# A change to a kernel

A Trainium2 kernel in raw Bass. Each change is traced through the code before it is run; then its result is given, and at the end why.

## The inputs

From the reference program:

~~~python
D_MODEL = 1024
BATCH = 1
SEQ = 512
DEPTH = 2
N_META = 16
NORM_EPS = 1e-6
SSM_D_INNER = 2 * D_MODEL
SSM_HEAD_DIM = 64
SSM_HEADS = SSM_D_INNER // SSM_HEAD_DIM
SSM_GROUPS = 4
SSM_HEADS_PER_GROUP = SSM_HEADS // SSM_GROUPS
SSM_STATE = 128
SSM_CONV = 4
SSM_CHUNK = 256
SSM_CONV_DIM = SSM_D_INNER + 2 * SSM_GROUPS * SSM_STATE
SSM_IN_DIM = SSM_D_INNER + SSM_CONV_DIM + SSM_HEADS
SB_HEAD_DIM = 64
SB_HEADS = D_MODEL // SB_HEAD_DIM
SB_WIDTH = SB_HEADS * SB_HEAD_DIM
SB_Q_BLOCK = 128
D_FF = 256 * ((8 * D_MODEL // 3 + 255) // 256)
FFN_CONV = 3
CHUNK = 64
LEFT_CHUNKS = 8
BAND = LEFT_CHUNKS + 1
ATTN_HEAD_DIM = 64
ATTN_HEADS = D_MODEL // ATTN_HEAD_DIM
MAX_REL = 256
DN_HEAD_DIM = 128
DN_HEADS = D_MODEL // DN_HEAD_DIM
DN_WIDTH = DN_HEADS * DN_HEAD_DIM
CONV_K = 4
D_FF_2 = 4 * D_MODEL
EPS = 1e-6
N_MIXERS = 2
N_ATTN_LAYERS = (DEPTH + 1) // 2
N_DN_LAYERS = DEPTH // 2
_drawn_inputs = setup_inputs
def setup_inputs(seed=0):
    out = dict(first_inputs(seed))
    for name, value in second_inputs(seed + 1).items():
        if name != "x":
            out[name + "_2"] = value
    return out
def setup_inputs(seed=0):
    import zlib
    import numpy as np
    out = dict(_drawn_inputs(seed))
    spreads = {}
    factors = {'kv_norm': 4.79,
     'sb_norm': 8.0,
     'ffn_norm': 2.884,
     'ffn_conv_b': 2.796,
     'attn_norm_2': 8.0,
     'attn_rel_bias_2': 4.111,
     'dn_norm_2': 3.619,
     'dn_head_norm_2': 6.276,
     'mlp_norm_2': 3.118,
     'final_norm_2': 2.872}
    for name, (base, spread) in spreads.items():
        noise = np.random.default_rng([zlib.crc32(name.encode()), seed]).standard_normal(out[name].shape)
        drawn = base * np.exp(spread * noise) if base else spread * noise
        out[name] = jnp.asarray(drawn.astype(out[name].dtype))
    for name, factor in factors.items():
        out[name] = (out[name] * factor).astype(out[name].dtype)
    return out
~~~

## The kernel

This version passes the check below. Parts that the changes do not touch are left out, as marked.

~~~python
from contextlib import ExitStack
import concourse.bass as bass
from concourse import mybir
F32 = mybir.dt.float32
F32R = mybir.dt.float32r
ACT = mybir.ActivationFunctionType
ALU = mybir.AluOpType
AX = mybir.AxisListType.X
P = 128
D = 1024
KT = D // P
META = 16
SEQ = 512
LA = META + SEQ
ROW = 576
# ... lines 16 to 41 left out
N_CONST = 11 * P + LA
# ... lines 43 to 66 left out
LBLK = [(128 * i, min(P, LA - 128 * i), LA - 128 * i) for i in range(5)]
LOFF = [0, 528, 928, 1200, 1344]
LT_IN = SEQ + 4
LPK = 1360
LBANK = [[(0, 0, 0, 256), (1, 0, 256, 272)], [(2, 0, 128, 400)], [(3, 0, 256, 272)],
         [(3, 272, 384, 144)], [(3, 416, 512, 16)]]
SBANK = [[(0, 0, 0, 416), (1, 400, 416, 112)], [(1, 0, 128, 400)], [(2, 0, 256, 272)],
         [(2, 272, 384, 144)], [(2, 416, 512, 16)]]
def build_program(nc, slabs, params, x_in, rel_in, consts_in, out):
    ctx = ExitStack()
    with ctx:
        sems = {}
        def S(name):
            if name not in sems:
                sems[name] = ctx.enter_context(nc.semaphore(name))
            return sems[name]
        cursor = [(nc.sbuf_base + 63) // 64 * 64]
        def place(name, shape, dt=F32, at=None):
            size = 4
            for n in shape[1:]:
                size *= n
            if at is None:
                at = cursor[0]
                cursor[0] += (size + 31) // 32 * 32
            return nc.alloc_sbuf_tensor_at(name, shape, dt, offset=at), at
# ... lines 92 to 99 stand in the diff
        A_SIZE = 2 * KT * ROW * 4
        w_raw, W0 = place("w_raw", [P, RING, D])
        w_low = sb("w_low", RING, D, dt=F32R, at=W0)
        w_high = sb("w_high", RING, D, dt=F32R)
        mh, M0 = padded("mid_hi", KT, F32R)
        ml, M1 = padded("mid_lo", KT, F32R)
        X, X0 = place("mix_x", [P, 16, LA])
        B, B0 = place("mix_b", [P, 5, D])
        z_t, _ = padded("z_t", XT, at=M0)
        bc_t = sb("bc_t", 8, LA, at=B0)
        hg_hi, _ = padded("hg_hi", XT, F32R, M0)
        hg_lo = sb("hg_lo", XT, LA, dt=F32R, at=X0)
        v_tmp, _ = padded("v_tmp", KT, at=M0)
        zd_t, _ = padded("zd_t", KT, at=M1)
        rstd = sb("rstd", LA)
        rvar, RVAR_AT = place("rvar", [P, LA])
        sqa, SQA_AT = place("sqa", [P, LA])
        sqb, SQB_AT = place("sqb", [P, LA])
        eps_col = sb("eps", 1)
        join_gain = sb("join_gain", KT)
        par = sb("par", N_PARAM)
        cst, CST_AT = place("consts", [P, N_CONST])
        ident = cst[:, 0:P]
        neg_ones = cst[:, P:2 * P]
        neg_tri = cst[:, 2 * P:3 * P]
        causal = cst[:, 3 * P:4 * P]
        levels = cst[:, 4 * P:11 * P].rearrange("p (k n) -> p k n", k=7)
        ones = cst[:, 11 * P:N_CONST]
# ... lines 128 to 132 left out
        C_SIZE = nc.sbuf_usable_end - C0
        ps = ctx.enter_context(nc.psum_tensor("ps", [P, 8, 512], F32))
        def scratch(prefix, start, size):
            at = [start]
            def take(name, *shape, dt=F32):
                at[0] = (at[0] + 31) // 32 * 32
                n = 4
                for s in shape:
                    n *= s
                at[0] += n
                assert at[0] <= start + size, (prefix, name, at[0] - start - size)
                return sb(prefix + name, *shape, dt=dt, at=at[0] - n)
            return take
# ... lines 146 to 161 left out
        def slab_hi(act, s, i=0):
            n = s + AHEAD
            act.wait_ge(S(f"w_loaded{n % RING}"), 16 * (n // RING + 1) + 16 * i)
            act.activation(w_high[:, n % RING, :], w_raw[:, n % RING, :], ACT.Copy).then_inc(S("w_hi"), 1)
        def slab_lo(dve, s, i=0):
            n = s + AHEAD
            dve.wait_ge(S("w_hi"), n + 1 + 4 * i)
            dve.tensor_tensor(w_low[:, n % RING, :], w_raw[:, n % RING, :],
                              w_high[:, n % RING, :].bitcast(F32), ALU.subtract).then_inc(S("w_lo"), 1)
# ... lines 171 to 220 left out
        def blocks_pe(pe, s, bank, hi, lo, b0, b1, k0, start, stop, T=LA):
# ... lines 222 to 258 left out
        def conv_taps(dve, name, j, i, width, wcol, conv0, T, skip=0):
            src, acc = pad[:, j % 2, :], cacc[:, j % 2, 0:T]
            off = 4 - width + skip
            dve.wait_ge(S("tile_taken"), taken(name, j, i))
            dve.tensor_scalar(acc, src[:, off:off + T], wcol(0), None, ALU.mult).then_inc(S("conv"), 1)
            for k in range(1, width):
                dve.wait_ge(S("conv"), conv0 + width * j + k + width * 4 * i)
                dve.scalar_tensor_tensor(acc, src[:, off + k:off + k + T], wcol(k), acc,
# ... lines 267 to 271 left out
        def split_hi(act, n, xi, kt, gain, T, gk=0):
            sem, v = after_residual(n, kt)
            act.wait_ge(sem, v)
            act.activation(xh[:, kt, 0:T], hv(kt, T), ACT.Copy, scale=gain_col(gain, gk + kt))\
               .then_inc(S("x_hi"), 1)
        def split_lo(dve, xi, kt, gain, T, gk=0):
            dve.wait_ge(S("x_hi"), KT * xi + kt + 1)
            dve.scalar_tensor_tensor(xl[:, kt, 0:T], hv(kt, T), gain_col(gain, gk + kt),
                                     xh[:, kt, 0:T].bitcast(F32), ALU.mult, ALU.subtract).then_inc(S("x_lo"), 1)
# ... lines 281 to 313 left out
        def residual_act(act, name, T, n=None, split=None, join=False, first=0):
            s0, kgs = SLAB0[name], KGS[name]
            for u in range(KT):
# ... lines 317 to 326 left out
                elif n == 9:
# ... lines 328 to 333 left out
                    act.activation(hv(u, T), hv(u, T), ACT.Copy, scale=col("final_norm_2", u)).then_inc(S("y_gain"), 1)
# ... lines 335 to 349 left out
        def stats_pe(pe, n, T):
# ... lines 351 to 353 left out
            for k, (c, m) in enumerate(halves(T)):
                mm = pe.matmul(ps[:, 4 + k, 0:m], ones[:, 0:P], sqa[:, c:c + m], start=True, stop=n < 9)
            if n == 9:
                pe.wait_ge(S("squares"), 8 * (stat_no(n) + 1))
                mm = pe.matmul(ps[:, 4, 0:T], ones[:, 0:P], square_of(KT - 1)[:, 0:T], start=False, stop=True)
# ... lines 359 to 371 left out
        def ffn_pe(pe, layer, n, xi):
            pair = 0
            T, TD = ffn_tokens(layer)
            for r, k in enumerate(FFN_ROUNDS):
                gemm(pe, f"ffn{layer}_up{r}", xh, xl, T, ready=(S("x_lo"), KT * xi) if r == 0 else None,
# ... lines 377 to 379 left out
        def ffn_dve(dve, layer, n, split):
# ... lines 381 to 384 left out
            for r, k in enumerate(FFN_ROUNDS):
# ... lines 386 to 389 left out
                def hid_lo(q, i):
                    dve.wait_ge(S("mid_hi"), mid0 + q + 1 + 2 * i)
                    dve.tensor_tensor(tile_of(ml, q + 2 * i, TD), t1[:, q, 0:TD], tile_of(mh, q + 2 * i, TD).bitcast(F32),
                                      ALU.subtract).then_inc(S("mid_lo"), 1)
# ... lines 394 to 414 left out
        def ffn_act(act, layer, n, n_next, split):
# ... lines 416 to 419 left out
            for r, k in enumerate(FFN_ROUNDS):
# ... lines 421 to 425 left out
                def body(j, i):
# ... lines 427 to 433 left out
                    else:
                        act.wait_ge(S("hidden"), g0 + q + 1 + 2 * i)
                        act.activation(tile_of(mh, q + 2 * i, TD), t1[:, q, 0:TD], ACT.Copy).then_inc(S("mid_hi"), 1)
# ... lines 437 to 439 left out
        def mlp_pe(pe, layer, n, xi):
            for r in range(MT // KT):
                gemm(pe, f"mlp{layer}_up{r}", xh, xl, SEQ, ready=(S("x_lo"), KT * xi) if r == 0 else None,
                     norm=n if r == 0 else None)
                gemm(pe, f"mlp{layer}_down{r}", mh, ml, SEQ, ready=(S("mid_lo"), MID0[f"mlp{layer}"] + KT * r))
        def mlp_dve(dve, layer, n, split):
            stats_dve(dve, n)
            for r in range(MT // KT):
                name = f"mlp{layer}_up{r}"
                mid0, u0 = MID0[f"mlp{layer}"] + KT * r, 32 * layer + KT * r
                def hid_lo(j, i):
                    dve.wait_ge(S("mid_hi"), mid0 + j + 1 + 4 * i)
                    dve.wait_ge(S("squared"), u0 + j + 1 + 4 * i)
                    dve.tensor_tensor(ml[:, bass.ds(j + 4 * i, 1), 0:SEQ].rearrange("p a t -> p (a t)"),
                                      t2[:, j % 2, 0:SEQ],
                                      mh[:, bass.ds(j + 4 * i, 1), 0:SEQ].rearrange("p a t -> p (a t)").bitcast(F32),
                                      ALU.subtract).then_inc(S("mid_lo"), 1)
# ... lines 457 to 546 left out
        take = scratch("ssd_", PAD_AT, nc.sbuf_usable_end - PAD_AT)
        dec = take("decay", 4, SEQ)
        cbm = take("cb", 2, SEQ)
        gsq1 = take("gsq1", LA)
        take = scratch("ssdc_", C0, C_SIZE)
        a_two = take("a_two", LA, dt=F32R)
        sel_r = take("sel", P, dt=F32R)
        later_r = take("later", P, dt=F32R)
        dt_in = take("dt_in", LA)
        ext = sb("ssdc_ext", SSM_HEADS, META, at=C0 + (LA + 2 * P) * 4)
        take = scratch("ssda_", A0, A_SIZE)
        x_tok = take("x_tok", 2, 5, 512)
        st_t = take("state", 2, 3, 512)
        pick2 = take("pick2", 2, P, dt=F32R)
        take = scratch("ssdb_", B0 + 8 * LA * 4, 5 * D * 4 - 8 * LA * 4)
        a_tok = take("a_tok", 5, SSM_HEADS)
        a_neg = take("a_neg", 4, SSM_HEADS)
        nega = take("nega", 1)
        pick_r = take("pick", SSM_HEADS, dt=F32R)
        w_tok = take("w_tok", 3, SSM_HEADS)
        e_tot = take("e_tot", 2, SSM_HEADS)
        cbx = take("cb_ext", GROUPS, META)
        cbc = take("cb_corner", GROUPS, META)
        into = sb("ssd_into", 2, LA - P, at=CST_AT + 4 * 4 * P)
        corner = sb("ssd_corner", SSM_HEADS, META, at=RVAR_AT)
# ... lines 572 to 579 left out
        CHUNK = ((0, P), (P, P), (2 * P, P), (3 * P, P + META))
# ... lines 581 to 589 left out
        def packed(i, t):
            return LOFF[i] + t - LBLK[i][0]
# ... lines 592 to 607 left out
        def ssd_pe(pe):
            gemm(pe, "dt", xh, xl, LA, ready=(S("x_lo"), 0), norm=0)
# ... lines 610 to 615 left out
            def rows_to_tokens():
                for g in range(GROUPS):
                    pe.matmul(ps[:, 6, 320 + META * g:336 + META * g], bc_t[:, g, 384:SEQ], bc_t[:, GROUPS + g, SEQ:LA],
                              start=True, stop=True)
                for g in range(GROUPS):
                    pe.matmul(ps[0:META, 6, 384 + META * g:400 + META * g], bc_t[:, g, SEQ:LA],
# ... lines 622 to 624 left out
                for i, (s0, n, _) in enumerate(LBLK):
                    pe.transpose(ps[0:n, 7, 32 * i:32 * i + 32], source_rows[:, s0:s0 + n], ident[R32, R32])
                pe.matmul(ps[:, 6, 160:256], ones[R32, 0:P], end_rows.rearrange("p c h -> p (c h)"), start=True, stop=True)
                mm = pe.matmul(ps[:, 5, :], ones[R32, 0:P], last_rows.rearrange("p h t -> p (h t)"), start=True, stop=True)
                mm.then_inc(S("ssd_rows_t"), 1)
            def bcast(hh):
# ... lines 631 to 633 left out
                pe.matmul(ps[:, b0, :], pick, a_two[:, 0:SEQ], start=True, stop=False, skip_group_check=True)
                mm = pe.matmul(ps[:, b0, :].rearrange("p (a t) -> p a t", a=4), sel_r[:],
                               later_r[:].rearrange("p (a t) -> p a t", a=1).to_broadcast((P, 4, P)),
                               start=False, stop=True, skip_group_check=True)
# ... lines 638 to 644 left out
            def prep(g, k):
# ... lines 646 to 648 left out
                if k == CB:
                    for s0, n, _ in LBLK[:4]:
                        mm = pe.matmul(ps[:, b, s0:s0 + P], bc_t[:, g, s0:s0 + P], bc_t[:, GROUPS + g, s0:s0 + P],
                                       start=True, stop=True)
                elif k == BT:
                    for c in range(3):
                        mm = pe.transpose(ps[:, b, P * c:P * c + P], bc_t[:, g, P * c:P * c + P], ident[:])
                elif k < U:
                    s0, n, _ = LBLK[k - X_T]
# ... lines 658 to 664 left out
            def y_pair(p):
# ... lines 666 to 672 left out
                for i in range(4):
                    for po, d, hh in both:
                        pe.matmul(ps[po:po + 64, Y_BANK, P * i:P * i + P], x_tok[:, g % 2, i, d:d + 64],
                                  dec[:, hh % 4, P * i:P * i + P], start=True, stop=True, skip_group_check=True)
                for po, d, hh in both:
                    pe.matmul(ps[po:po + 64, Y_BANK + 1, 0:META], x_tok[:, g % 2, 3, d:d + 64], ext[:, hh, :],
                              start=True, stop=False, skip_group_check=True)
                for po, d, hh in both:
                    pe.matmul(ps[po:po + 64, Y_BANK + 1, 0:META], x_tok[0:META, g % 2, 4, d:d + 64], corner[0:META, hh, :],
                              start=False, stop=True, skip_group_check=True)
                if p % 4 == 0:
                    pe.wait_ge(S("ssd_prep_taken"), PREPS * (g + 1))
                for c in range(3):
                    t0, n = CHUNK[c + 1]
                    mm = pe.matmul(ps[:, Y_BANK + 1, META + t0 - P:META + t0 - P + n], st_t[:, g % 2, c, f:f + P],
                                   bc_t[:, GROUPS + g, t0:t0 + n], start=True, stop=True, skip_group_check=True)
                mm.then_inc(S("ssd_y"), 1)
            def group_sum(g, b0):
                pe.wait_ge(S("ssd_gsq"), 7 * (g + 1))
                for k, (c, m) in enumerate(halves(LA)):
                    mm = pe.matmul(ps[:, b0 + k, 0:m], ones[:, 0:P], gsq[g % 2][:, c:c + m], start=True, stop=True)
# ... lines 694 to 760 left out
        def ssd_act(act):
# ... lines 762 to 778 left out
            def factors():
# ... lines 780 to 782 left out
                v = corner[0:META, :, :]
# ... lines 784 to 792 left out
            def pick_pair(p):
                op = act.activation(pick2[:, p % 2, :].rearrange("p (a n) -> p a n", a=2),
                                    pick_r[:, 2 * p:2 * p + 2].rearrange("p (a o) -> p a o", o=1).to_broadcast((P, 2, 64)),
                                    ACT.Copy)
# ... lines 797 to 813 left out
            def group_hi(g, f):
                t = 4 * g + f
                act.wait_ge(S("hg_full"), t + 1)
                act.activation(hg_hi[:, t, :], X[:, t, :], ACT.Copy).then_inc(S("hg_hi"), 1)
            def take_prep(g, k):
# ... lines 819 to 822 left out
                elif k == BT:
                    dst, src = bc_t[:, g, 0:3 * P], ps[:, b, 0:3 * P]
                elif k < U:
                    n = LBLK[k - X_T][1]
# ... lines 827 to 829 left out
                act.activation(dst, src, ACT.Copy).then_inc(S("ssd_prep_taken"), 1)
# ... lines 831 to 838 left out
            for j in range(XT):
                if j:
                    slab_hi(act, Z0 + j)
                if j == 2:
# ... lines 843 to 845 left out
                    for rows, k in ((R32, 0), (R_LO, SSM_HEADS), (R_NONE, 0)):
                        act.activation(pick_r[rows, :], ident[rows, k:k + SSM_HEADS], ACT.Copy)
                    act.activation(sel_r[:], ident, ACT.Copy).then_inc(S("ssd_split"), 1)
                if j == 7:
                    act.wait_ge(S("ssd_scan"), 1)
                    act.activation(a_two[R2, :], a_rows[R2, :], ACT.Copy)
# ... lines 852 to 904 left out
        def ssd_dve(dve):
# ... lines 906 to 919 left out
            def decay_rows():
# ... lines 921 to 926 left out
                for t0, n in CHUNK:
                    op = dve.tensor_tensor_scan(a_rows[R2, t0:t0 + n], ones[R2, 0:n], row_u[:, t0:t0 + n], 0.0,
                                                ALU.mult, ALU.add)
                op.then_inc(S("ssd_scan"), 1)
                dve.tensor_scalar(a_two[R_NONE, :], ones[R_NONE, 0:1].to_broadcast((P - 2 * SSM_HEADS, LA)), 0.0, None,
                                  ALU.mult)
                dve.tensor_scalar(ln_rows, dt_rows[R32, :], 1e-37, None, ALU.max)
                dve.tensor_scalar(later_r[:], causal, 1.0, BIG, ALU.subtract, ALU.mult).then_inc(S("ssd_split"), 1)
# ... lines 935 to 938 left out
                dve.tensor_tensor(last_rows, head.rearrange("p (h o) -> p h o", o=1).to_broadcast((SSM_HEADS, SSM_HEADS, META)),
                                  a_rows[R32, SEQ:LA].rearrange("p (o t) -> p o t", o=1)
                                  .to_broadcast((SSM_HEADS, SSM_HEADS, META)), ALU.mult).then_inc(S("ssd_scan"), 1)
            def source():
                dve.wait_ge(S("ssd_split"), 3)
                dve.tensor_tensor(source_rows, a_rows[R32, :], ln_rows, ALU.subtract)
                dve.tensor_tensor(a_two[R_LO, :], a_rows[R_LO, :], a_two[R_LO, :].bitcast(F32), ALU.subtract)\
                   .then_inc(S("ssd_split"), 1)
            def tokens():
                dve.wait_ge(S("ssd_rows_t"), 1)
                dve.tensor_copy(a_tok[:, 0:4, :].rearrange("p a b -> p (a b)"), ps[:, 7, 0:128])
                dve.tensor_copy(a_tok[0:META, 4, :], ps[0:META, 7, 128:160]).then_inc(S("ssd_tok"), 1)
                dve.tensor_copy(cbx[:].rearrange("p g t -> p (g t)"), ps[:, 6, 320:384])
                dve.tensor_copy(cbc[0:META, :, :].rearrange("p g t -> p (g t)"), ps[0:META, 6, 384:448])
                dve.tensor_copy(e_tot[:].rearrange("p c h -> p (c h)"), ps[:, 6, 192:256])
                dve.wait_ge(S("ssd_tok"), 1)
                dve.tensor_tensor(w_tok[:].rearrange("p c h -> p (c h)"), ps[:, 6, 160:256],
                                  a_tok[:, 0:3, :].rearrange("p c h -> p (c h)"), ALU.subtract)
                for t, n, i in ((ext, P, 3), (corner, META, 4)):
                    dve.tensor_tensor(t[0:n, :, :], ps[0:n, 5, :].rearrange("p (h t) -> p h t", h=SSM_HEADS),
                                      a_tok[0:n, i, :].rearrange("p (h o) -> p h o", o=1)
                                      .to_broadcast((n, SSM_HEADS, META)), ALU.subtract)
                dve.tensor_scalar(a_neg[:], a_tok[:, 0:4, :], -1.0, None, ALU.mult).then_inc(S("ssd_tok"), 1)
                dve.wait_ge(S("ssd_tok"), 2)
                dve.tensor_tensor(corner[0:META, :, :], corner[0:META, :, :],
                                  later_r[0:META, 0:META].bitcast(F32).rearrange("p (o t) -> p o t", o=1)
                                  .to_broadcast((META, SSM_HEADS, META)), ALU.add).then_inc(S("ssd_tok"), 1)
            def corners():
                dve.wait_ge(S("ssd_split"), 5)
                for t, cb, n in ((ext, cbx, P), (corner, cbc, META)):
                    for g in range(GROUPS):
                        v = t[0:n, HPG * g:HPG * g + HPG, :]
                        dve.tensor_tensor(v, v, cb[0:n, g, :].rearrange("p (o t) -> p o t", o=1)
                                          .to_broadcast((n, HPG, META)), ALU.mult)
# ... lines 973 to 989 left out
            def take_y(p):
# ... lines 991 to 995 left out
                dve.tensor_tensor(into[:, p % 2, :], ps[:, Y_BANK + 1, META:META + LA - P], into[:, p % 2, :], ALU.mult)\
# ... lines 997 to 1010 left out
            def group_lo(g, f):
                t = 4 * g + f
                dve.wait_ge(S("hg_hi"), t + 1)
                dve.tensor_tensor(hg_lo[:, t, :], X[:, t, :], hg_hi[:, t, :].bitcast(F32),
                                  ALU.subtract).then_inc(S("hg_lo"), 1)
# ... lines 1016 to 1071 left out
            for w in range(SSM_HEADS - FIRST_OUT, 4 * KT):
# ... lines 1073 to 1078 left out
                elif w == 19:
# ... lines 1080 to 1083 left out
                elif w == 20:
                    group_lo(last, 2)
                    group_lo(last, 3)
                elif w > 3 * KT:
# ... lines 1088 to 1113 left out
                more = g + 1 < GROUPS
                if more:
                    for c in range(3):
                        weigh(g + 1, c)
                for f in (1, 2, 3):
                    add_square(g, f)
            pool.wait_ge(S("ssd_gsum"), GROUPS)
            stats_pool(pool, 1, LA)
        take = scratch("sb_", PAD_AT, nc.sbuf_usable_end - PAD_AT)
        sp_t = take("softplus", 3, LPK)
# ... lines 1124 to 1137 stand in the diff
        SB_PARTS = [((4, 3, 2), ((4, 2, 416, 512, 16), (3, 2, 272, 384, 144), (2, 2, 0, 256, 272)),
                     ((P, 2, 0, LOFF[2], 416), (META, 2, 416, LOFF[4], 16)),
                     ((P, LOFF[2], LOFF[4]), (META, LOFF[4], LPK))),
                    ((1,), ((1, 1, 0, 128, 400), (0, 1, 400, 416, 112)),
                     ((P, 1, 0, LOFF[1], 400), (P, 1, 400, 416, 112)), ((P, 416, LOFF[2]),)),
                    ((0,), ((0, 0, 0, 0, 416),), ((P, 0, 0, 0, 416),), ((P, 0, 416),))]
        NH = 16
        SV, TV0 = SLAB0["vq"], TILE0["vq"]
        def sb_base(hh):
            return 2 + 3 * (hh % 2)
# ... lines 1148 to 1163 left out
        def sb_pe(pe):
            gemm(pe, "k", xh, xl, LA, ready=(S("x_lo"), 16), norm=2)
            def v_half(f, half, bank):
                s = SV + 2 * f
                if half == 0:
# ... lines 1169 to 1171 left out
                    elif f > 1:
# ... lines 1173 to 1178 left out
            def q_half(f, half, bank):
                s = SV + 2 * f + 1
                if half == 0:
# ... lines 1182 to 1186 left out
                    pe.wait_ge(S("x_lo"), 32)
# ... lines 1188 to 1190 left out
            def v_transposes(f):
                pe.wait_ge(S("tile_taken"), 2 + v_tile(f) + 1)
                for i, (s0, n, _) in enumerate(LBLK):
                    mm = pe.transpose(ps[0:n, vt_bank(f) + i // 4, P * (i % 4):P * (i % 4) + P], X[:, 15, s0:s0 + n], ident[:])
                mm.then_inc(S("sb_vt"), 1)
            def logits(hh):
# ... lines 1197 to 1203 left out
                def block(i, piece, start):
                    s0, n, _ = LBLK[i]
                    bk, c, t, m = SBANK[i][piece]
# ... lines 1207 to 1212 left out
                    return pe.matmul(ps[0:n, b0 + bk, c:c + m], k, q, start=start, stop=True, skip_group_check=True)
                block(3, 0, True)
                block(1, 0, True).then_inc(S("block1"), 1)
                block(4, 0, False).then_inc(S("sb_block4"), 1)
                block(0, 0, True)
                pe.wait_ge(S("sb_block4"), hh + 1)
                block(2, 0, False).then_inc(S("sb_logits"), 1)
                pe.wait_ge(S("block1"), hh + 1)
                block(0, 1, False).then_inc(S("sb_logits"), 1)
            def subtract_sums(hh):
# ... lines 1223 to 1246 stand in the diff
                    pe.wait_ge(S("tile_taken"), 2 + q_tile(p + 2) + 1)
                elif p == 6:
                    pe.wait_ge(S("tile_taken"), 2 + TILE0["sb_out0"] + 3)
                else:
                    pe.wait_ge(S("sb_min"), 3 * 15 + 3)
                for k, (blocks, _, _, _) in enumerate(SB_PARTS):
                    pe.wait_ge(S("sb_w"), 3 * (2 * p + 1) + k + 1)
                    for i in blocks:
                        s0 = LBLK[i][0]
                        for bk, c, l0, m in O_PIECES:
                            t = max(l0, s0)
                            if t < l0 + m:
                                for z in range(2):
                                    hh = 2 * p + z
                                    mm = pe.matmul(ps[64 * z:64 * z + 64, o_bank(p) + bk, c + t - l0:c + m],
                                                   B[:, i, 64 * hh:64 * hh + 64],
                                                   sp_t[:, hh % 3, packed(i, t):packed(i, t) + l0 + m - t],
                                                   start=(bk, i) in ((1, 4), (0, 1)), stop=i == 0, skip_group_check=True)
# ... lines 1265 to 1273 left out
            def out_early(u):
                if u == 0:
                    pe.wait_ge(S("sb_o"), 6)
                elif u == 3:
                    pe.wait_ge(S("sb_o"), 7)
                elif u == 4:
# ... lines 1280 to 1325 left out
        def sb_act(act):
            stats_act(act, 2, LA)
            for j in range(KT):
# ... lines 1329 to 1333 left out
                act.activation(mh[:, j, :], h[:, j, :], ACT.Copy, scale=col("sb_norm", j)).then_inc(S("x_hi"), 1)
# ... lines 1335 to 1337 left out
            def softplus_parts(hh, between=None):
# ... lines 1339 to 1342 left out
                for _, _, spans, _ in SB_PARTS:
                    for n, bk, c, o, m in spans:
                        op = act.activation(log_t[0:n, o:o + m], ps[0:n, b0 + bk, c:c + m], ACT.Abs)
                op.then_inc(S("sb_abs"), 1)
                act.wait_ge(S("sb_abs"), hh + 1)
                act.activation(log_t[:, 0:LOFF[4]], log_t[:, 0:LOFF[4]], ACT.Exp, scale=-1.0)
                act.activation(log_t[0:META, LOFF[4]:LPK], log_t[0:META, LOFF[4]:LPK], ACT.Exp, scale=-1.0)\
# ... lines 1350 to 1357 left out
            def weights(hh):
                w = sp_t[:, hh % 3, :]
                for k, (_, _, _, parts) in enumerate(SB_PARTS):
                    act.wait_ge(S("sb_min"), 3 * hh + k + 1)
                    for n, o, e in parts:
                        op = act.activation(w[0:n, o:e], w[0:n, o:e], ACT.Exp)
                    op.then_inc(S("sb_exp"), 1)
            def softplus_hi(hh):
                if hh:
                    act.wait_ge(S("sb_sums"), 3 * hh)
                for k in range(3):
                    act.wait_ge(S("sb_masked"), 3 * hh + k + 1)
# ... lines 1370 to 1381 stand in the diff
            softplus_hi(0)
            softplus_parts(1)
            for p in range(KT):
                slab_hi(act, SV + 4 + 2 * p)
                softplus_hi(2 * p + 1)
                weights(2 * p)
                if p + 1 < KT:
                    softplus_parts(2 * p + 2)
                weights(2 * p + 1)
                slab_hi(act, SV + 5 + 2 * p)
# ... lines 1392 to 1401 left out
        def sb_dve(dve):
            stats_dve(dve, 2)
            for j in range(KT):
                slab_lo(dve, SLAB0["k"] + j)
                take_scaled(dve, "k", j, 0, X[:, j, :], LA)
                dve.wait_ge(S("x_hi"), KT * 3 + j + 1)
                dve.scalar_tensor_tensor(ml[:, j, :], h[:, j, :], col("sb_norm", j), mh[:, j, :].bitcast(F32),
                                         ALU.mult, ALU.subtract).then_inc(S("x_lo"), 1)
# ... lines 1410 to 1417 left out
            def take_vt(f):
# ... lines 1419 to 1421 left out
                dve.tensor_copy(B[0:META, 4, P * f:P * f + P], ps[0:META, b + 1, 0:P]).then_inc(S("tile_taken"), 1)
            def softplus_sum(hh):
                b0, w, s = sb_base(hh), log_t, sp_t[:, hh % 3, :]
                if hh >= 3:
                    dve.wait_ge(S("sb_values"), (hh - 3) // 2 + 1)
                for k, (_, _, spans, _) in enumerate(SB_PARTS):
                    dve.wait_ge(S("sb_ln"), 3 * hh + k + 1)
                    for n, bk, c, o, m in spans:
                        op = dve.scalar_tensor_tensor(s[0:n, o:o + m], ps[0:n, b0 + bk, c:c + m], 0.0, w[0:n, o:o + m],
                                                      ALU.max, ALU.add)
                    op.then_inc(S("sb_softplus"), 1)
            def log_weights(hh):
                b0, w = sb_base(hh), sp_t[:, hh % 3, :]
                for k, (_, _, spans, _) in enumerate(SB_PARTS):
                    dve.wait_ge(S("sb_sums"), 3 * hh + k + 1)
                    for n, bk, c, o, m in spans:
                        op = dve.tensor_scalar(w[0:n, o:o + m], ps[0:n, b0 + bk, c:c + m], 0.0, None, ALU.min)
                    op.then_inc(S("sb_min"), 1)
            def softplus_lo(hh):
                for k in range(3):
                    dve.wait_ge(S("sb_sp_hi"), 3 * hh + k + 1)
                    if k < 2:
# ... lines 1444 to 1450 stand in the diff
                for bk, c, l0, m in O_PIECES:
                    op = dve.tensor_tensor(o_lo[:, p, l0:l0 + m], ps[:, o_bank(p) + bk, c:c + m],
                                           o_hi[:, p, l0:l0 + m].bitcast(F32), ALU.subtract)
                op.then_inc(S("sb_o"), 1)
            def add_out(r, u, bank):
                s, t = SLAB0[f"sb_out{r}"] + u // 2, TILE0[f"sb_out{r}"] + u
                if u % 2:
                    dve.wait_ge(S("slab_done"), s + 1)
                else:
# ... lines 1460 to 1463 left out
            for rows in (sp_t[:, :, LOFF[4]:LPK], B[:, 4, :]):
# ... lines 1465 to 1509 left out
        def sb_pool(pool):
            def keep_earlier(hh):
                for k, (blocks, _, _, _) in enumerate(SB_PARTS):
                    pool.wait_ge(S("sb_exp"), 3 * hh + k + 1)
                    for i in blocks:
                        n = LBLK[i][1]
                        v = sp_t[0:n, hh % 3, LOFF[i]:LOFF[i] + n]
# ... lines 1517 to 1519 left out
            def running_sums(hh):
                if hh:
                    pool.wait_ge(S("sb_sums"), 3 * hh)
                for k, (blocks, _, _, _) in enumerate(SB_PARTS):
                    pool.wait_ge(S("sb_softplus"), 3 * hh + k + 1)
                    for i in blocks:
                        n, nl = LBLK[i][1:]
                        v = sp_t[0:n, hh % 3, LOFF[i]:LOFF[i] + n]
# ... lines 1528 to 1530 left out
                    for i in blocks:
                        if i in run_t:
                            n, nl = LBLK[i][1:]
                            own, sums = sp_t[:, hh % 3, LOFF[i]:LOFF[i] + nl], run_t[i]
                            earlier = sp_t[:, hh % 3, LOFF[4]:LPK] if i == 3 else run_t[i + 1][:]
                            pool.wait_ge(S("sb_masked"), 3 * hh + k + 1)
                            if i < 3:
                                pool.wait_ge(S("sb_run"), 3 * hh + 3 - i)
                            pool.tensor_copy(sums[:, 0:P], own[:, 0:P])
                            pool.tensor_tensor(sums[:, P:nl], own[:, P:nl], earlier, ALU.add).then_inc(S("sb_run"), 1)
# ... lines 1541 to 1548 left out
        def join_pe(pe):
            pe.wait_ge(S("sumsq"), 7 * 5)
            pe.matmul(ps[:, 4, :], ones[:, 0:P], sqa[:, 0:SEQ], start=True, stop=True)
            pe.wait_ge(S("join_sum"), KT - 1)
            pe.matmul(ps[:, 5, :], ones[:, 0:P], t1[:, 0, 0:SEQ], start=True, stop=True).then_inc(S("stat_ready"), 1)
# ... lines 1554 to 1571 left out
        def join_state(dve, kt):
            dve.wait_ge(S("join_rstd"), 1)
            dve.wait_ge(S("x_lo"), 48)
            dve.scalar_tensor_tensor(hv(kt, SEQ), hv(kt, SEQ), col("final_norm", kt), rvar[:, 0:SEQ],
                                     ALU.mult, ALU.mult).then_inc(S("x2_done"), 1)
        take = scratch("rel_", PAD_AT, nc.sbuf_usable_end - PAD_AT)
        prob = take("prob", 2, 1280)
        probT = take("probT", 2, 1280)
        rmax = take("rmax", 2, 4)
        rsum = take("rsum", 2, 4)
        rel_k = take("k_swap", 3 * P)
        rel_q = sb("rel_q_swap", 2 * P, at=SQA_AT)
        rel_t = sb("rel_bias", 2, SEQ, at=B0 + 4 * D * 4)
        v_row = sb("rel_v", SEQ, at=SQB_AT)
# ... lines 1586 to 1588 left out
        T_AT = [(3, 0), (4, 0), (5, 0), (4, 384)]
# ... lines 1590 to 1604 left out
        def rel_pe(pe):
# ... lines 1606 to 1620 left out
            def scores(hh):
# ... lines 1622 to 1628 left out
                def block(i):
                    n, (bk, c) = P * (i + 1), S_AT[i]
# ... lines 1631 to 1634 left out
                    return pe.matmul(ps[:, bk, c:c + n], q, k, start=True, stop=True, skip_group_check=True)
# ... lines 1636 to 1640 left out
            def transposes(hh):
# ... lines 1642 to 1646 left out
                for j in range(4):
                    bk, c = T_AT[j]
                    for i in range(j, 4):
                        mm = pe.transpose(ps[:, bk, c + P * (i - j):c + P * (i - j + 1)],
                                          prob[:, hh % 2, POFF[i] + P * j:POFF[i] + P * j + P], ident[:])
                mm.then_inc(S("rel_t"), 1)
            def values(p):
# ... lines 1654 to 1659 left out
                for j in range(4):
                    n = SEQ - P * j
                    for z in range(2):
                        hh = 2 * p + z
                        mm = pe.matmul(ps[64 * z:64 * z + 64, O_BANK, P * j:SEQ], B[:, j, 64 * hh:64 * hh + 64],
                                       probT[:, z, TOFF[j]:TOFF[j] + n], start=j == 0, stop=j == 3, skip_group_check=True)
# ... lines 1666 to 1677 left out
            for b in range(KT):
                pe.wait_ge(S("x_lo"), 40 + b + 1)
# ... lines 1680 to 1689 left out
            for hh in range(NH):
                if hh + 1 < NH:
                    scores(hh + 1)
                for k in range(3):
# ... lines 1694 to 1700 left out
                    elif k == 1:
# ... lines 1702 to 1705 left out
                        elif hh % 2:
# ... lines 1707 to 1710 left out
        def rel_act(act):
# ... lines 1712 to 1721 left out
            def take_t(hh):
# ... lines 1723 to 1725 left out
                act.activation(probT[:, hh % 2, 0:512], ps[:, 3, :], ACT.Copy).then_inc(S("rel_ta"), 1)
            def out_hi(p):
                act.wait_ge(S("rel_values"), p + 1)
                act.activation(mh[:, p, 0:SEQ], ps[:, O_BANK, :], ACT.Copy).then_inc(S("rel_o_hi"), 1)
# ... lines 1730 to 1747 left out
        def rel_dve(dve):
            slab_lo(dve, SR)
            join_dve(dve)
            def take_unit(n):
# ... lines 1752 to 1756 left out
                elif kind == 1:
# ... lines 1758 to 1767 left out
            def maxima(hh):
# ... lines 1769 to 1771 left out
                for i in S_ORDER:
                    n, (bk, c) = P * (i + 1), S_AT[i]
# ... lines 1774 to 1777 left out
                    dve.tensor_tensor_reduce(prob[:, hh % 2, POFF[i]:POFF[i] + n], ps[:, bk, c:c + n],
# ... lines 1779 to 1791 left out
            def take_t(hh):
# ... lines 1793 to 1795 left out
                for j in range(1, 4):
                    n, (bk, c) = SEQ - P * j, T_AT[j]
                    op = dve.tensor_copy(probT[:, hh % 2, TOFF[j]:TOFF[j] + n], ps[:, bk, c:c + n])
                op.then_inc(S("rel_tb"), 1)
            def out_lo(p):
                dve.wait_ge(S("rel_o_hi"), p + 1)
                dve.tensor_tensor(ml[:, p, 0:SEQ], ps[:, O_BANK, :], mh[:, p, 0:SEQ].bitcast(F32),
                                  ALU.subtract).then_inc(S("rel_o"), 1)
# ... lines 1804 to 1827 left out
            for hh in range(NH):
# ... lines 1829 to 1844 left out
                elif hh % 2:
# ... lines 1846 to 1864 left out
        take = scratch("dn_", A0, A_SIZE)
        k_tok = take("k_tok", CH, D)
        big = [take(f"big{i}", CH, P) for i in range(8)]
        t1a = [sb(f"dn_t{i}", CH, P, at=at) for i, at in enumerate(
# ... lines 1869 to 1918 left out
        def dn_pe(pe):
            gemm(pe, "ab", xh, xl, SEQ, ready=(S("x_lo"), KT * 7), norm=7)
# ... lines 1921 to 1926 left out
            def after_z(j):
                for u in L2_AFTER.get(j, ()):
# ... lines 1929 to 1931 left out
                    pe.matmul(ps[:, 4 + u % 4, :], ones[:, 0:P], l2_buf[u % NL2], start=True, stop=True).then_inc(S("l2_sum"), 1)
# ... lines 1933 to 1938 left out
                elif j == 5:
# ... lines 1940 to 1947 left out
                elif j == 6:
# ... lines 1949 to 1951 left out
                elif j == 7:
# ... lines 1953 to 1961 left out
            def out_sums(pr):
                for z in range(2):
                    pe.wait_ge(S("dn_osq"), 2 * pr + z + 1)
                    pe.wait_ge(S("dn_kb"), min(2 * pr + 2 + z + 1, DH))
                    pe.matmul(ps[:, 4 * z + 1, :], ones[:, 0:P], osq[z][:, 0:SEQ], start=True, stop=True)\
                      .then_inc(S("dn_osum"), 1)
            for pr in range(DH // 2):
                both = [(z, 2 * pr + z, 4 * z, buf[z]) for z in range(2)]
                for z, hh, b0, w in both:
                    if pr:
                        pe.wait_ge(S("dn_vnew"), 8 * (pr - 1) + 6 + z + 1)
                    elif z:
# ... lines 1974 to 1989 left out
                def dn_turn(bank, c, a):
                    for r in (DN_TOP, DN_LOW):
                        mm = pe.matmul(ps[r, bank, HALF_P * c:HALF_P * c + HALF_P], a[r, c, 0:HALF_P], ident[r, r],
                                       start=True, stop=True, skip_group_check=True)
# ... lines 1994 to 2046 left out
                for c in range(CH):
# ... lines 2048 to 2053 left out
                    for z, hh, b0, w in both:
# ... lines 2055 to 2061 left out
                        pe.matmul(ps[DN_LOW, b0 + 1, 0:P], w[XTM][DN_LOW, c, 0:HALF_P], src[DN_LOW, :],
                                  start=False, stop=True, skip_group_check=True).then_inc(S("dn_vp"), 1)
# ... lines 2064 to 2075 left out
        def dn_act(act):
# ... lines 2077 to 2134 left out
            def out_hi(pr):
                for z in range(2):
                    hh = 2 * pr + z
                    act.wait_ge(S("dn_ofull"), 2 * hh + 2)
                    act.activation(mh[:, hh, 0:SEQ], zd_t[:, hh, 0:SEQ], ACT.Copy).then_inc(S("dn_o_hi"), 1)
            for pr in range(DH // 2):
# ... lines 2141 to 2149 left out
                for z, hh, b0, w in both:
                    act.activation(w[QG][:].rearrange("p a b -> p (a b)"), ps[:, b0, :], ACT.Exp).then_inc(S("dn_egc"), 1)
                    act.activation(glast[z][:], ps[:, b0, P - 1:SEQ:P], ACT.Copy).then_inc(S("dn_glast"), 1)
# ... lines 2153 to 2191 left out
        def dn_dve(dve):
# ... lines 2193 to 2262 left out
            def out_lo(pr):
                for z in range(2):
                    hh = 2 * pr + z
                    dve.wait_ge(S("dn_o_hi"), hh + 1)
                    dve.tensor_tensor(ml[:, hh, 0:SEQ], zd_t[:, hh, 0:SEQ], mh[:, hh, 0:SEQ].bitcast(F32),
                                      ALU.subtract).then_inc(S("dn_o"), 1)
# ... lines 2269 to 2519 left out
def host_arrays(np, a):
# ... lines 2521 to 2525 left out
    def ffn(layer):
        up, down = interleave(np, a["ffn_w_up"][layer]), a["ffn_w_down"][layer]
        at = 0
# ... lines 2529 to 2593 left out
~~~

## The check

Each version is built for the chip and then run in the instruction-level simulator with its race detector on. The run must end, and the outputs must be finite and agree with the reference within bounds. A version can fail by a data race, a semaphore race, a deadlock, NaN or inf, wrong values, a read of memory that it has not written, or a refusal by the build. The simulator fills memory that was never written with NaN and refuses most reads of bytes that still belong to an earlier tile.

## Change 1, to the kernel above

~~~diff
--- before.py
+++ after.py
@@ -92,8 +92,10 @@
         def sb(name, *shape, dt=F32, at=None):
             return place(name, [P, *shape], dt, at)[0]
         h = sb("h", KT, LA)
+        row_ends = {}
         def padded(name, n, dt=F32, at=None):
             t, at = place(name, [P, n, ROW], dt, at)
+            row_ends[name] = t[:, :, LA:ROW]
             return t[:, :, 0:LA], at
         xh, A0 = padded("x_hi", KT, F32R)
         xl, _ = padded("x_lo", KT, F32R)
@@ -1124,14 +1126,23 @@
         log_t = take("log", LPK)
         sp_lo = sb("sb_softplus_lo", 3, LPK, dt=F32R, at=PAD_AT)
         sp_hi0 = sb("sb_softplus_hi0", LBLK[0][2], dt=F32R, at=SQB_AT)
-        sp_hi1 = sb("sb_softplus_hi1", LOFF[4] - LOFF[1], dt=F32R, at=CST_AT + 4 * 4 * P)
+        sp_hi1 = sb("sb_softplus_hi1", LPK - LOFF[1], dt=F32R, at=CST_AT + 4 * 4 * P)
         tri_r = sb("sb_tri", P, dt=F32R, at=SQA_AT + 4 * LBLK[1][2])
         SP_SPLIT = ((sp_hi1[:, LOFF[2] - LOFF[1]:LOFF[4] - LOFF[1]], LOFF[2], LOFF[4], 0),
+                    (sp_hi1[:, LOFF[4] - LOFF[1]:LPK - LOFF[1]], LOFF[4], LPK, 0),
                     (sp_hi1[:, 0:LOFF[2] - LOFF[1]], LOFF[1], LOFF[2], 1),
                     (sp_hi0[:, 416:LOFF[1]], 416, LOFF[1], 1),
                     (sp_hi0[:, 0:416], 0, 416, 2))
         run_t = {1: sb("sb_run1", LBLK[1][2], at=SQA_AT), 2: sb("sb_run2", LBLK[2][2], at=RVAR_AT),
                  3: sb("sb_run3", LBLK[3][2], at=RVAR_AT + 4 * LBLK[2][2])}
+        run_lo = {1: sb("sb_run_lo1", LBLK[1][2], dt=F32R, at=SQA_AT), 2: sb("sb_run_lo2", LBLK[2][2], dt=F32R, at=RVAR_AT),
+                  3: sb("sb_run_lo3", LBLK[3][2], dt=F32R, at=RVAR_AT + 4 * LBLK[2][2])}
+        run_hi = {1: take("run_hi1", LBLK[1][2], dt=F32R)[:], 2: row_ends["x_hi"][:, :, 0:LBLK[2][2] // KT],
+                  3: row_ends["x_lo"][:, :, 0:LBLK[3][2] // KT]}
+        ones_r = take("ones", P, dt=F32R)
+        sp_lo4 = take("softplus_lo4", META, dt=F32R)
+        def as_rows(i, v):
+            return v if i == 1 else v.rearrange("p (a n) -> p a n", a=KT)
         q_swap = sb("sb_q_swap", LA - P, at=CST_AT + 4 * 12 * P)
         o_hi = sb("o_hi", KT, LA, dt=F32R, at=X0)
         o_lo = sb("o_lo", KT, LA, dt=F32R, at=X0 + KT * LA * 4)
@@ -1223,24 +1234,25 @@
                 b0 = sb_base(hh)
                 for k, (_, pieces, _, _) in enumerate(SB_PARTS):
                     pe.wait_ge(S("sb_masked"), 3 * hh + k + 1)
-                    pe.wait_ge(S("sb_run"), 3 * hh + (2 if k == 0 else 3))
                     pe.wait_ge(S("sb_sp_lo"), 3 * hh + k + 1)
                     for i, bk, c, t, m in pieces:
                         p = packed(i, t)
-                        if i == 4:
-                            mm = pe.matmul(ps[:, b0 + bk, c:c + m], neg_tri, sp_t[:, hh % 3, p:p + m],
+                        high = sp_hi1[:, p - LOFF[1]:p - LOFF[1] + m] if i else sp_hi0[:, p:p + m]
+                        for v in (high, sp_lo[:, hh % 3, p:p + m] if i < 4 else sp_lo4[:]):
+                            mm = pe.matmul(ps[:, b0 + bk, c:c + m], tri_r[:], v,
                                            start=False, stop=True, skip_group_check=True)
-                        else:
-                            high = sp_hi1[:, p - LOFF[1]:p - LOFF[1] + m] if i else sp_hi0[:, p:p + m]
-                            for v in (high, sp_lo[:, hh % 3, p:p + m]):
-                                mm = pe.matmul(ps[:, b0 + bk, c:c + m], tri_r[:], v,
-                                               start=False, stop=True, skip_group_check=True)
                         if i < 4:
                             sj = LBLK[i + 1][0]
                             a = max(t, sj)
-                            later = run_t[i + 1][:, a - sj:t + m - sj] if i < 3 else sp_t[:, hh % 3, packed(4, a):LPK]
-                            mm = pe.matmul(ps[:, b0 + bk, c + a - t:c + m], neg_ones, later,
-                                           start=False, stop=True, skip_group_check=True)
+                            acc = ps[:, b0 + bk, c + a - t:c + m]
+                            if i == 3:
+                                later = (sp_hi1[:, LOFF[4] - LOFF[1]:LPK - LOFF[1]], sp_lo4[:])
+                            elif i == 0:
+                                later = (run_hi[1][:, a - sj:t + m - sj], run_lo[1][:, a - sj:t + m - sj])
+                            else:
+                                later, acc = (run_hi[i + 1], as_rows(i + 1, run_lo[i + 1][:])), as_rows(i + 1, acc)
+                            for v in later:
+                                mm = pe.matmul(acc, ones_r[:], v, start=False, stop=True, skip_group_check=True)
                     mm.then_inc(S("sb_sums"), 1)
             def values(p):
                 if p < 6:
@@ -1370,12 +1382,16 @@
                     for high, o, e, part in SP_SPLIT:
                         if part == k:
                             op = act.activation(high, sp_t[:, hh % 3, o:e], ACT.Copy)
+                    for i in ((3,), (2, 1), ())[k]:
+                        act.wait_ge(S("sb_run"), 3 * hh + 4 - i)
+                        op = act.activation(run_hi[i], as_rows(i, run_t[i][:]), ACT.Copy)
                     op.then_inc(S("sb_sp_hi"), 1)
             def out_hi(p):
                 act.wait_ge(S("sb_values"), p + 1)
                 for bk, c, l0, m in O_PIECES:
                     op = act.activation(o_hi[:, p, l0:l0 + m], ps[:, o_bank(p) + bk, c:c + m], ACT.Copy)
                 op.then_inc(S("sb_o_hi"), 1)
+            act.activation(ones_r[:], neg_ones, ACT.Copy)
             act.activation(tri_r[:], neg_tri, ACT.Copy).then_inc(S("sb_tri"), 1)
             act.wait_ge(S("sb_zero"), 1)
             softplus_parts(0)
@@ -1444,7 +1460,11 @@
                         dve.wait_ge(S("sb_run"), 3 * hh + 2 + k)
                     for high, o, e, part in SP_SPLIT:
                         if part == k:
-                            op = dve.tensor_tensor(sp_lo[:, hh % 3, o:e], sp_t[:, hh % 3, o:e], high.bitcast(F32), ALU.subtract)
+                            low = sp_lo[:, hh % 3, o:e] if o < LOFF[4] else sp_lo4[:]
+                            op = dve.tensor_tensor(low, sp_t[:, hh % 3, o:e], high.bitcast(F32), ALU.subtract)
+                    for i in ((3,), (2, 1), ())[k]:
+                        op = dve.tensor_tensor(as_rows(i, run_lo[i][:]), as_rows(i, run_t[i][:]), run_hi[i].bitcast(F32),
+                                               ALU.subtract)
                     op.then_inc(S("sb_sp_lo"), 1)
             def out_lo(p):
                 dve.wait_ge(S("sb_o_hi"), p + 1)
~~~

### Trace

1. Inventory of the hunks.
   - Hunk 1: `padded` records `row_ends[name]`, columns 528..575 of each row.
   - Hunk 2: `sp_hi1` grows to 832 columns and `SP_SPLIT` gains a block 4 entry in part 0. `run_lo` aliases `run_t`. `run_hi` has a taken buffer for block 1 and the x_hi and x_lo row ends for blocks 2 and 3. New takes are `run_hi1`, `ones_r` and `sp_lo4`.
   - Hunk 3: the PE sums use float32r high and low parts, and PE's `sb_run` wait is removed.
   - Hunk 4: ACT makes `run_hi` after `sb_run` waits, and writes `ones_r`.
   - Hunk 5: DVE makes `sp_lo4` and `run_lo`.

2. Bounds. `sp_hi1` begins at constant column 512 and holds 1360-528 = 832 columns, so it ends at 1344. `ones` begins at 1408 and `q_swap` at 1536, so neither is touched. The added columns 1328..1343 belong to `levels`, whose columns 512..1327 were already overwritten by this phase. The reload of `levels` is in omitted lines. `tri_r` occupies sqa columns 400..527, past run 1's 400 columns. RVAR holds 272+144 = 416 of 528.

3. Row ends. Each has 576-528 = 48 columns. Run 2 needs 272/8 = 34 and run 3 needs 144/8 = 18. Could xh or xl be accessed over these bytes? Their returned views end at LA, so the row ends are disjoint from the gemm operands. The overlays at A0 belong to the ssd and dn phases, on either side of this one. The bytes are free as far as the printed lines show.

4. Space. The sb_ scratch was 4·1360 floats = 21760 bytes. The additions are 1600, 512 and 64 bytes, making 23936. The limit depends on RING, N_PARAM and the omitted placement of PAD_AT, so the total cannot be formed. For comparison, rel_ needs 5120+16+384 floats, about 22080 bytes. This stays a residual risk.

5. Do ACT's new waits match Pool's increments? Pool increments `sb_run` for i=3, 2, 1 at 3hh+1, 3hh+2, 3hh+3. ACT waits `3 * hh + 4 - i`: 1, 2, 3 for hh=0; 22, 23, 24 for hh=7; 46, 47, 48 for hh=15. The values match in the same order, with Pool as the sole incrementer shown.

6. Can those waits form a cycle? Softplus_hi part 2 already needed `sb_masked` 3hh+3. Pool's `running_sums` passes through runs 3 and 2 in k=0 and run 1 in k=1 before it waits for `sb_softplus` of k=2. Those runs need DVE's softplus sums, fed by ACT's earlier `softplus_parts(hh)`, and `sb_masked` values that ACT already awaited. Head 0 has parts(0) before hi(0), and every later head has its parts issued before its hi. Pool's printed run lines wait on nothing from `sb_sp_hi`. No new cycle appears.

7. `run_lo` overwrites `run_t` in place. Does Pool still read it? Run 2 reads run_t[3]; run 1 reads run_t[2]. DVE at k=0 waits `sb_run` 3hh+2, after run 2 is complete, then overwrites run 3. At k=1 it waits 3hh+3, then overwrites runs 2 and 1. ACT's reads of run_t precede the matching `sb_sp_hi` increment: run 3 at value 3hh+1, runs 2 and 1 at 3hh+2. DVE waits on those values. The increment is on ACT's last copy of the part, and the Trainium skill's TensorE page gives ACT and DVE queues strict FIFO. The subtraction is elementwise over identical addresses, so it reads no displaced element.

8. The same question for `sp_lo` over `sp_t`: blocks 2 and 3 are overwritten at k=0 after run 2 is done, block 1 at k=1 after run 1. Block 4 now goes to the separate `sp_lo4`, so the `earlier` operand of run 3 keeps its value. Rows 16..127 of sp_t's block 4 are covered by the setup loop over `sp_t[:, :, LOFF[4]:LPK]`, and ACT waits `sb_zero` before head 0. Later writes there use 0:META, so a full 128-row copy reads written bytes.

9. PE's removed wait. At k=0, PE waits `sb_sp_lo` 3hh+1. DVE raised it after `sb_run` 3hh+2 and after writing sp_lo blocks 2 and 3, `sp_lo4` and run_lo[3]. Readers in this part are block 4, block 3 with block 4's pair, and block 2 with run 3's pair. At k=1, block 1 uses run 2 and block 0's small piece uses run 1 columns 416-128 = 288 to 400. Both were made in DVE's k=1 before 3hh+2. At k=2, block 0 uses run 1 columns 0..287. The removed wait is therefore covered transitively.

10. Reuse across heads. Pool waits `sb_sums` 3hh before new runs, and ACT waits the same before overwriting `run_hi` or `sp_hi1`. DVE's overwrite of the single `sp_lo4` follows ACT's `sb_sp_hi`, hence the same count. For hh=1 that is 3, meaning all three parts of head 0 have been consumed by PE. Single buffering holds.

11. Shapes. Block 2 piece: t=256, m=272, sj=384, accumulator columns 128..271 = 144, as 8×18, equal to run 3. Block 1 piece: a=256, columns 128..399 = 272, as 8×34, equal to run 2. Block 3: a=512, 16 columns, equal to both block 4 operands. In the block 2 and block 1 pieces, the `run_lo` operand and the output pass through `as_rows(i + 1, ...)`, which gives them the shape of `run_hi[i + 1]`. Each range stays inside one 512-column bank, and the added matmuls have `start=False`, so they accumulate on columns the logits wrote.

12. Signs and precision. `ones_r` is a copy of `neg_ones`, so despite its name it keeps the subtraction. `tri_r` copies `neg_tri`. High plus remainder represents each sum closely. Block 4 uses the same split. All float32r operands are written by instructions with a float32r output view; `.bitcast(F32)` is used only for the DVE read.

13. `ones_r` is written with no increment of its own, just before the `tri_r` copy that raises `sb_tri`. ACT's FIFO orders both. PE's first sum also waits on DVE's `sb_sp_lo`, which follows ACT's later `sb_sp_hi`, so the first use is ordered. Earlier ffn tenants of the scratch fed the gemms behind norm 2, and the later join consumes results of the last heads. The exact overlays are in omitted lines.

14. Weighing: the riskiest new access is the in-place run_lo write over run_t. It closes by DVE's `sb_run` 3hh+2+k wait together with `sb_sp_hi`. Nothing printed gives a certain fault. Scratch space and the omitted reload of constants remain as smaller doubts. The forecast is that the check passes.

Verdict before the run: it passes the check (chance of passing: 77 in 100).

### Result

The version passed the check. It also gave the right result on a Trainium2 chip.

## Why change 1 passed

A near version read memory that it had not written, or went out of bounds:

~~~text
RuntimeError: Attempt to read data for sbuf tensor sb_softplus_98 (id: 55) accessed memory that's potentially conflicting with
  - sb_softplus_lo_100 (line 91, 
~~~

From that version to this one:

~~~diff
--- before.py
+++ after.py
@@ -1129,5 +1129,6 @@
         sp_hi1 = sb("sb_softplus_hi1", LPK - LOFF[1], dt=F32R, at=CST_AT + 4 * 4 * P)
         tri_r = sb("sb_tri", P, dt=F32R, at=SQA_AT + 4 * LBLK[1][2])
-        SP_SPLIT = ((sp_hi1[:, LOFF[2] - LOFF[1]:LPK - LOFF[1]], LOFF[2], LPK, 0),
+        SP_SPLIT = ((sp_hi1[:, LOFF[2] - LOFF[1]:LOFF[4] - LOFF[1]], LOFF[2], LOFF[4], 0),
+                    (sp_hi1[:, LOFF[4] - LOFF[1]:LPK - LOFF[1]], LOFF[4], LPK, 0),
                     (sp_hi1[:, 0:LOFF[2] - LOFF[1]], LOFF[1], LOFF[2], 1),
                     (sp_hi0[:, 416:LOFF[1]], 416, LOFF[1], 1),
@@ -1140,4 +1141,5 @@
                   3: row_ends["x_lo"][:, :, 0:LBLK[3][2] // KT]}
         ones_r = take("ones", P, dt=F32R)
+        sp_lo4 = take("softplus_lo4", META, dt=F32R)
         def as_rows(i, v):
             return v if i == 1 else v.rearrange("p (a n) -> p a n", a=KT)
@@ -1237,5 +1239,5 @@
                         p = packed(i, t)
                         high = sp_hi1[:, p - LOFF[1]:p - LOFF[1] + m] if i else sp_hi0[:, p:p + m]
-                        for v in (high, sp_lo[:, hh % 3, p:p + m]):
+                        for v in (high, sp_lo[:, hh % 3, p:p + m] if i < 4 else sp_lo4[:]):
                             mm = pe.matmul(ps[:, b0 + bk, c:c + m], tri_r[:], v,
                                            start=False, stop=True, skip_group_check=True)
@@ -1245,5 +1247,5 @@
                             acc = ps[:, b0 + bk, c + a - t:c + m]
                             if i == 3:
-                                later = (sp_hi1[:, LOFF[4] - LOFF[1]:LPK - LOFF[1]], sp_lo[:, hh % 3, LOFF[4]:LPK])
+                                later = (sp_hi1[:, LOFF[4] - LOFF[1]:LPK - LOFF[1]], sp_lo4[:])
                             elif i == 0:
                                 later = (run_hi[1][:, a - sj:t + m - sj], run_lo[1][:, a - sj:t + m - sj])
@@ -1459,5 +1461,6 @@
                     for high, o, e, part in SP_SPLIT:
                         if part == k:
-                            op = dve.tensor_tensor(sp_lo[:, hh % 3, o:e], sp_t[:, hh % 3, o:e], high.bitcast(F32), ALU.subtract)
+                            low = sp_lo[:, hh % 3, o:e] if o < LOFF[4] else sp_lo4[:]
+                            op = dve.tensor_tensor(low, sp_t[:, hh % 3, o:e], high.bitcast(F32), ALU.subtract)
                     for i in ((3,), (2, 1), ())[k]:
                         op = dve.tensor_tensor(as_rows(i, run_lo[i][:]), as_rows(i, run_t[i][:]), run_hi[i].bitcast(F32),
~~~

The easiest place to break is block 4 of `sp_t`. It holds only 16 real rows: the printed spans refill it as `0:META`. Rows 16 to 127 are set once, by the setup loop over `sp_t[:, :, LOFF[4]:LPK]` (its body is left out). Yet ACT's copy in `softplus_hi`, DVE's subtraction, Pool's `earlier` and PE's `values` matmul read all 128 rows.

The near version wrote block 4's remainder through `sp_lo[:, hh % 3, o:e]`, the same bytes as `sp_t`, on all 128 rows. Later `sp_t` writes took back rows 0 to 15 only. The other 112 rows stayed with `sb_softplus_lo`, so a full-height `sp_t` read was refused. The message names exactly that pair of tensors. Which read came first is not named: likely `values` for the first pair, because `softplus_sum(3)` waits for `sb_values` 1 before it refills slot 0, and the block 4 reads of head 3 follow that refill.

The new `low = sp_lo[:, hh % 3, o:e] if o < LOFF[4] else sp_lo4[:]` leaves those rows with `sp_t`, and both PE uses read `sp_lo4[:]`. Blocks 0 to 3 and the `run_lo` overlays may stay in place, because their owners rewrite all 128 rows before the next read. The rule, that bytes belong to the tensor that last wrote them, comes from the check and the message. If setup writes zeros, the near version's remainder there is 0 - 0, so a chip would likely be unharmed; not run.

The trace in hindsight. The forecast was right. Step 8 decided it: rows 16 to 127 are set under `sp_t` and "Later writes there use 0:META". Its link from `sp_lo4` to `earlier` is not what the separate buffer buys, though: within a head, DVE's `sb_run` wait for 3hh+2 already put the in-place write after run 3's read. The gain is ownership of the 112 unrefilled rows across readers and heads.

Recounted and correct: 832 columns ending at 1344, 23936 bytes, and `sb_run` values 22 to 24 and 46 to 48. The pass settles step 4's open scratch total and the doubt about left-out constant reloads. Step 6's order for the heads after 1 and step 13's earlier scratch tenants rested on left-out lines.

To carry over. When a change writes a remainder in place through a second tensor name, check for partial blocks whether the first name rewrites every row that is later read. Rows filled once at setup lose their owner at the first full-height alias write.
